# A change to a kernel

A Trainium2 kernel in raw Bass. Each change is traced through the code before it is run; then its result is given, and at the end why.

## The reference

~~~python
import jax, jax.numpy as jnp
from jax import lax
import numpy as np
D_MODEL = 1024
BATCH = 1
SEQ = 256
DEPTH = 2
CHUNK = 64
MEM_LEN = 256
D_MIX = D_MODEL
D_POOL = D_MIX // 4
D_SCONV = (D_MIX - D_POOL) // 2
D_CONF = D_MIX - D_POOL - D_SCONV
POOL_WINDOWS = (2, 4, 8, 16)
N_POOL_GROUPS = len(POOL_WINDOWS)
POOL_GROUP = D_POOL // N_POOL_GROUPS
SCONV_WIDTH = 3
CONF_WIDTH = 31
SPLITS = (D_POOL, D_POOL + D_SCONV, D_POOL + 2 * D_SCONV, D_POOL + 3 * D_SCONV,
          D_POOL + 3 * D_SCONV + D_CONF)
D_IN = D_POOL + 3 * D_SCONV + 2 * D_CONF
N_MEM_HEADS = 4
MEM_HEAD_DIM = D_MODEL // N_MEM_HEADS
D_FF = 2816
N_EXPERTS = 8
TOP_K = 2
D_FF_EXPERT = 3584
N_DENSE = (DEPTH + 1) // 2
N_MOE = DEPTH // 2
EPS = 1e-6
kernel_name = "hybrid_pool_sconv_conformer_moe_trunk"
def rms_norm(x, g):
    xf = x.astype(jnp.float32)
    y = xf * lax.rsqrt(jnp.mean(xf * xf, axis=-1, keepdims=True) + EPS)
    return (y * g.astype(jnp.float32)).astype(x.dtype)
def layer_norm(x, g, b):
    xf = x.astype(jnp.float32)
    mu = jnp.mean(xf, axis=-1, keepdims=True)
    xc = xf - mu
    y = xc * lax.rsqrt(jnp.mean(xc * xc, axis=-1, keepdims=True) + EPS)
    return (y * g.astype(jnp.float32) + b.astype(jnp.float32)).astype(x.dtype)
def causal_depthwise_conv(x, w):
    k, c = w.shape
    return lax.conv_general_dilated(
        x, w[:, None, :].astype(x.dtype), window_strides=(1,), padding=[(k - 1, 0)],
        dimension_numbers=('NWC', 'WIO', 'NWC'), feature_group_count=c)
def multiscale_pool(u, pool_w, pool_scale):
    b, s, _ = u.shape
    uf = u.astype(jnp.float32).reshape(b, s, N_POOL_GROUPS, POOL_GROUP)
    csum = jnp.cumsum(uf, axis=1)
    t = jnp.arange(s, dtype=jnp.int32)
    means = []
    for g, win in enumerate(POOL_WINDOWS):
        cg = csum[:, :, g]
        lagged = jnp.pad(cg, ((0, 0), (win, 0), (0, 0)))[:, :s]
        count = jnp.minimum(t + 1, win).astype(jnp.float32)[None, :, None]
        means.append((cg - lagged) / count)
    pooled = jnp.stack(means, axis=2) - uf
    y = jnp.einsum('bsgc,gcd->bsgd', pooled, pool_w.astype(jnp.float32)).reshape(b, s, D_POOL)
    return (y * pool_scale.astype(jnp.float32)).astype(u.dtype)
def mixer_block(h, w_in, pool_w, pool_scale, sconv_w, conf_w, conf_b, conf_ln_g, conf_ln_b,
                group_norm_g, w_out):
    z = h @ w_in
    u_pool, u_s, gate_b, gate_c, conf_a, conf_gate = jnp.split(z, SPLITS, axis=-1)
    y_a = multiscale_pool(u_pool, pool_w, pool_scale)
    y_b = gate_b * causal_depthwise_conv(gate_c * u_s, sconv_w)
    hc = conf_a * jax.nn.sigmoid(conf_gate)
    hc = causal_depthwise_conv(hc, conf_w) + conf_b
    y_c = jax.nn.silu(layer_norm(hc, conf_ln_g, conf_ln_b))
    y = jnp.concatenate([
        rms_norm(y_a, group_norm_g[:D_POOL]),
        rms_norm(y_b, group_norm_g[D_POOL:D_POOL + D_SCONV]),
        rms_norm(y_c, group_norm_g[D_POOL + D_SCONV:]),
    ], axis=-1)
    return y @ w_out
def memory_cross_attention(h, mem_k, mem_v, w_q, w_o):
    b, s, _ = h.shape
    q = (h @ w_q).reshape(b, s, N_MEM_HEADS, MEM_HEAD_DIM)
    scores = jnp.einsum('bshd,bmhd->bhsm', q, mem_k).astype(jnp.float32) * (MEM_HEAD_DIM ** -0.5)
    probs = jax.nn.softmax(scores, axis=-1).astype(h.dtype)
    o = jnp.einsum('bhsm,bmhd->bshd', probs, mem_v).reshape(b, s, D_MODEL)
    return o @ w_o
def swiglu(h, w_gu, w_down):
    g, u = jnp.split(h @ w_gu, 2, axis=-1)
    return (jax.nn.silu(g) * u) @ w_down
def moe_swiglu(h, w_router, w_gu, w_down):
    b, s, d = h.shape
    t = h.reshape(b * s, d)
    logits = (t @ w_router).astype(jnp.float32)
    top_vals, top_idx = lax.top_k(logits, TOP_K)
    top_w = jax.nn.softmax(top_vals, axis=-1)
    gates = jnp.sum(jax.nn.one_hot(top_idx, N_EXPERTS, dtype=jnp.float32) * top_w[..., None], axis=1)
    gates = gates.astype(t.dtype)
    out = jnp.zeros_like(t)
    for e in range(N_EXPERTS):
        out = out + gates[:, e:e + 1] * swiglu(t, w_gu[e], w_down[e])
    return out.reshape(b, s, d)
def setup_inputs(seed: int = 0) -> dict:
    key = jax.random.key(seed)
    ks = jax.random.split(key, 32)
    def nrm(k, shape, scale):
        return jax.random.normal(k, shape, dtype=jnp.float32) * scale
    def gain(k, shape):
        return 1.0 + 0.1 * jax.random.normal(k, shape, dtype=jnp.float32)
    L = DEPTH
    return {
        'x': nrm(ks[0], (BATCH, SEQ, D_MODEL), 1.0),
        'mem': nrm(ks[1], (BATCH, MEM_LEN, D_MODEL), 1.0),
        'mix_norm_g': gain(ks[2], (L, D_MODEL)),
        'w_in': nrm(ks[3], (L, D_MODEL, D_IN), D_MODEL ** -0.5),
        'pool_w': nrm(ks[4], (L, N_POOL_GROUPS, POOL_GROUP, POOL_GROUP), POOL_GROUP ** -0.5),
        'pool_scale': gain(ks[5], (L, D_POOL)),
        'sconv_w': nrm(ks[6], (L, SCONV_WIDTH, D_SCONV), SCONV_WIDTH ** -0.5),
        'conf_w': nrm(ks[7], (L, CONF_WIDTH, D_CONF), CONF_WIDTH ** -0.5),
        'conf_b': nrm(ks[8], (L, D_CONF), 0.02),
        'conf_ln_g': gain(ks[9], (L, D_CONF)),
        'conf_ln_b': nrm(ks[10], (L, D_CONF), 0.02),
        'group_norm_g': gain(ks[11], (L, D_MIX)),
        'w_out': nrm(ks[12], (L, D_MIX, D_MODEL), D_MIX ** -0.5),
        'mem_norm_g': gain(ks[13], (D_MODEL,)),
        'w_mem_kv': nrm(ks[14], (D_MODEL, 2 * D_MODEL), D_MODEL ** -0.5),
        'xattn_norm_g': gain(ks[15], (L, D_MODEL)),
        'w_q': nrm(ks[16], (L, D_MODEL, D_MODEL), D_MODEL ** -0.5),
        'w_o': nrm(ks[17], (L, D_MODEL, D_MODEL), D_MODEL ** -0.5),
        'ffn_norm_g': gain(ks[18], (L, D_MODEL)),
        'w_gu_dense': nrm(ks[19], (N_DENSE, D_MODEL, 2 * D_FF), D_MODEL ** -0.5),
        'w_down_dense': nrm(ks[20], (N_DENSE, D_FF, D_MODEL), D_FF ** -0.5),
        'w_router': nrm(ks[21], (N_MOE, D_MODEL, N_EXPERTS), D_MODEL ** -0.5),
        'w_gu_moe': nrm(ks[22], (N_MOE, N_EXPERTS, D_MODEL, 2 * D_FF_EXPERT), D_MODEL ** -0.5),
        'w_down_moe': nrm(ks[23], (N_MOE, N_EXPERTS, D_FF_EXPERT, D_MODEL), D_FF_EXPERT ** -0.5),
        'final_norm_g': gain(ks[24], (D_MODEL,)),
    }
def reference(x, mem, mix_norm_g, w_in, pool_w, pool_scale, sconv_w, conf_w, conf_b, conf_ln_g,
              conf_ln_b, group_norm_g, w_out, mem_norm_g, w_mem_kv, xattn_norm_g, w_q, w_o,
              ffn_norm_g, w_gu_dense, w_down_dense, w_router, w_gu_moe, w_down_moe, final_norm_g):
    b, m, _ = mem.shape
    mem_k, mem_v = jnp.split(rms_norm(mem, mem_norm_g) @ w_mem_kv, 2, axis=-1)
    mem_k = mem_k.reshape(b, m, N_MEM_HEADS, MEM_HEAD_DIM)
    mem_v = mem_v.reshape(b, m, N_MEM_HEADS, MEM_HEAD_DIM)
    for l in range(DEPTH):
        x = x + mixer_block(rms_norm(x, mix_norm_g[l]), w_in[l], pool_w[l], pool_scale[l], sconv_w[l],
                            conf_w[l], conf_b[l], conf_ln_g[l], conf_ln_b[l], group_norm_g[l], w_out[l])
        x = x + memory_cross_attention(rms_norm(x, xattn_norm_g[l]), mem_k, mem_v, w_q[l], w_o[l])
        h = rms_norm(x, ffn_norm_g[l])
        if l % 2 == 0:
            x = x + swiglu(h, w_gu_dense[l // 2], w_down_dense[l // 2])
        else:
            x = x + moe_swiglu(h, w_router[l // 2], w_gu_moe[l // 2], w_down_moe[l // 2])
    return rms_norm(x, final_norm_g)
_drawn_inputs = setup_inputs
def setup_inputs(seed=0):
    import zlib
    import numpy as np
    out = dict(_drawn_inputs(seed))
    spreads = {}
    factors = {'xattn_norm_g': 2.779}
    for name, (base, spread) in spreads.items():
        noise = np.random.default_rng([zlib.crc32(name.encode()), seed]).standard_normal(out[name].shape)
        drawn = base * np.exp(spread * noise) if base else spread * noise
        out[name] = __import__('jax').numpy.asarray(drawn.astype(out[name].dtype))
    for name, factor in factors.items():
        out[name] = (out[name] * factor).astype(out[name].dtype)
    return out
~~~

## The kernel

This version passes the check below. Parts that the changes do not touch are left out, as marked.

~~~python
from contextlib import ExitStack
import concourse.bass as bass
from concourse import mybir
ALU = mybir.AluOpType
ACT = mybir.ActivationFunctionType
AX = mybir.AxisListType
F32 = mybir.dt.float32
F32R = mybir.dt.float32r
I32 = mybir.dt.int32
U32 = mybir.dt.uint32
P = 128
D = 1024
S = 256
NT = S // P
KD = D // P
EPS = 1e-6
NPOOL, NSC, NCONF = 2, 3, 3
NZ = NPOOL + 3 * NSC + 2 * NCONF
TAPS, SCTAPS = 31, 3
# ... lines 20 to 23 left out
E = 8
FE = 3584
CE = FE // 512
SLOTS = 128
PIECE = 2048
RAW = 7
SPLIT = 3
AHEAD = SPLIT - 1
AHEAD_E = SPLIT
C_ID, C_ONE, C_TRI, C_IOTA, C_INV = 0, 128, 256, 384, 512
C_IOTA8 = C_INV + 2 * S
C_MEAN = C_IOTA8 + 8
C_ALL = C_MEAN + 128
ROWS = {}
_at = 0
for _name, _n in (("pool_scale", 2 * NPOOL), ("sconv_w", 2 * SCTAPS * NSC), ("conf_b", 2 * NCONF),
                  ("conf_ln_g", 2 * NCONF), ("conf_ln_b", 2 * NCONF), ("group_norm_g", 2 * KD)):
    ROWS[_name] = _at
# ... lines 42 to 48 stand in the diff
    out = {}
    for m in range(layer + 1):
        for name, pieces, chunks in (("win", N_WIN, len(WIN_CHUNKS)), ("kv", N_KV * (m == 0), 4 * (m == 0)),
                                     ("wout", N_SQ, 4), ("wq", N_SQ, 2), ("wo", N_SQ, 2),
# ... lines 53 to 55 left out
            q += pieces
            n += chunks
    out["end"] = (q, n)
    return out
# ... lines 60 to 73 stand in the diff
    return (0 if j == 0 else 3 * j - 1) + (kind == "up")
def trunk(nc, x, mem, mix_norm_g, w_in, pool_w, pool_scale, sconv_w, conf_w, conf_b, conf_ln_g,
          conf_ln_b, group_norm_g, w_out, mem_norm_g, w_mem_kv, xattn_norm_g, w_q, w_o, ffn_norm_g,
          w_gu_dense, w_down_dense, w_router, w_gu_moe, w_down_moe, final_norm_g, table, out):
    with ExitStack() as ctx:
        def sb(name, shape, dt=F32, scope=ctx):
            return scope.enter_context(nc.sbuf_tensor(name, shape, dt))
# ... lines 81 to 85 left out
        res = sb("res", [P, NT, D])
# ... lines 87 to 90 left out
        cst = sb("cst", [P, C_ALL])
        rows = sb("rows", [P, 3, P])
        par = sb("par", [P, NROW + 2 * NCW])
# ... lines 94 to 98 left out
        ident, ones = cst[:, C_ID:C_ID + P], cst[:, C_ONE:C_ONE + P]
# ... lines 100 to 107 left out
        hpad = sb("hpad", [P, NCONF, TAPS - 1 + S], scope=dense)
        upad = sb("upad", [P, NPOOL, 16 + S], scope=dense)
        win2 = sb("win2", [P, NPOOL, 16 + S], scope=dense)
        win4 = sb("win4", [P, NPOOL, 16 + S], scope=dense)
# ... lines 112 to 131 left out
        prod = [sb(f"prod{i}", [P, 512], scope=moe) for i in range(2)]
# ... lines 133 to 159 left out
        bank = [ctx.enter_context(nc.psum_tensor(f"bank{i}", [P, 512], F32)) for i in range(8)]
        pair = ((bank[0], bank[1]), (bank[2], bank[3]))
        scr = xn[:, :, :].rearrange("p t d -> p (t d)").rearrange("p (b s) -> p b s", s=S)
        z_sq = scr
# ... lines 164 to 169 stand in the diff
        used = sem("used")
        pair_free = [sem(f"pair_free{i}") for i in range(2)]
        s_x = [sem(f"x_in{t}") for t in range(NT)]
        s_mem, s_cst, s_rows, s_wr, s_pw = (sem(n) for n in ("mem_in", "cst_in", "rows_in", "wr_in", "poolw_in"))
        conf_silu = sem("conf_silu")
        ffn_half = sem("ffn_first_half")
        group_a, out_half = sem("out_pool_sconv"), sem("out_first_half")
        diags, conv_pe, conv_act = sem("diags"), sem("conv_pe"), sem("conv_act")
# ... lines 178 to 180 left out
        pads = sem("pads_zeroed")
        bd_zero = sem("pool_bd_zeroed")
        par_t = sem("par_transposed")
        par_c = sem("par_copied")
        norm_ss, norm_sd, norm_x = sem("norm_ss"), sem("norm_sd"), sem("norm_x")
        norm_t, norm_hi, norm_lo = sem("norm_t"), sem("norm_hi"), sem("norm_lo")
        mix_dve, mix_act, mix_pe, mix_pool = sem("mix_dve"), sem("mix_act"), sem("mix_pe"), sem("mix_pool")
# ... lines 188 to 191 left out
        chain = sem("dve_chain")
# ... lines 193 to 206 left out
        def kn(w, rows0, nk, c0, n):
            return w[rows0:rows0 + nk * P, c0:c0 + n].rearrange("(k p) n -> p k n", p=P)
        def dense_stream():
            for layer in range(2):
                for b0, nb in WIN_CHUNKS[:-1]:
                    for half in range(2):
                        yield kn(w_in[layer], half * 512, 4, b0 * P, 512)
                yield kn(w_in[layer], 0, KD, 0, P)
                if layer == 0:
                    for c in range(4):
                        for half in range(2):
                            yield kn(w_mem_kv, half * 512, 4, c * 512, 512)
                for i in range(4):
                    yield kn(w_out[layer], i * 256, 2, 0, D)
                for w in (w_q[layer], w_o[layer]):
# ... lines 222 to 304 left out
        def _(pool):
# ... lines 306 to 313 left out
            for name, src in (("pool_scale", pool_scale), ("conf_b", conf_b), ("conf_ln_g", conf_ln_g),
                              ("conf_ln_b", conf_ln_b), ("group_norm_g", group_norm_g)):
                src = src.rearrange("l (b p) -> (l b) p", p=P)
                pool.dma_start(rows[ROWS[name]:ROWS[name] + src.shape[0], 0, :], src).then_inc(s_rows, 16)
            src = sconv_w.rearrange("l k (b p) -> (l k b) p", p=P)
            pool.dma_start(rows[ROWS["sconv_w"]:ROWS["sconv_w"] + src.shape[0], 0, :], src).then_inc(s_rows, 16)
            for layer in range(2):
                src = conf_w[layer].rearrange("k (b p) -> (k b) p", p=P)
# ... lines 322 to 327 left out
            nc.gpsimd.memset(win16[:, :], 0.0).then_inc(pads, 1)
# ... lines 329 to 336 left out
            pool.wait_ge(pads, 1)
            steps = [0]
            def link(ins):
                steps[0] += 1
                ins.then_inc(pchain, 1)
                pool.wait_ge(pchain, steps[0])
            pool.wait_ge(s_cst, 16)
            for layer in range(2):
# ... lines 345 to 352 stand in the diff
                link(nc.gpsimd.tensor_tensor(win8[:, H:], win4[:, 1, H:], win4[:, 1, H - 4:H - 4 + S], ALU.add))
                link(nc.gpsimd.tensor_tensor(win16[:, H:], win8[:, H:], win8[:, H - 8:H - 8 + S], ALU.add))
                inv = cst[:, C_INV:C_INV + 2 * S].rearrange("p (b s) -> p b s", b=2)
# ... lines 356 to 359 left out
                nc.gpsimd.tensor_tensor(z[:, 0:NPOOL, :], z[:, 0:NPOOL, :], upad[:, :, H:],
                                        ALU.subtract).then_inc(mix_pool, 1)
# ... lines 362 to 369 left out
        def _(act):
# ... lines 371 to 373 left out
            def preload(function):
                c = next(unread)
                nc.scalar.activation(small[:, c:c + 1], eps_col, function)
            qn = [0]
            def hi_upto(q):
                while qn[0] <= q:
                    split_hi(act, qn[0], SIZES[qn[0]] if qn[0] < MOE0 else PIECE)
                    qn[0] += 1
            def norm(n, src=res, landed=None, last_adds=None):
                preload(ACT.Sqrt)
                for c in range(2):
                    if last_adds is not None:
                        act.wait_ge(added, last_adds + (c + 1))
                    elif landed is None:
                        act.wait_ge(res_added, 2 * (n - 2) + c + 1)
                    elif c == 0:
                        act.wait_ge(landed, 16)
                    cols = slice(c * 512, (c + 1) * 512)
                    nc.scalar.activation(xn[:, 0, cols], src[:, 0, cols], ACT.Square,
                                         accum_out=part[:, 0, c:c + 1]).then_inc(squared, 1)
                act.wait_ge(norm_ss, n + 1)
                nc.scalar.activation(sd, ss, ACT.Sqrt, scale=1.0 / D, bias=eps_col).then_inc(norm_sd, 1)
            def norm_split(n):
                for g in range(2):
                    for t in range(NT):
                        act.wait_ge(norm_t, 4 * n + 2 * g + t + 1)
                        nc.scalar.activation(act_hi[:, 4 * g:4 * g + 4, t * P:(t + 1) * P],
                                             bank[4 + 2 * g + t][:, :].rearrange("p (k s) -> p k s", k=4),
                                             ACT.Copy).then_inc(norm_hi, 1)
# ... lines 403 to 405 left out
            for layer in range(2):
                q0, n0 = BASE[layer]["win"]
                norm_i = 0 if layer == 0 else 4
                if layer:
                    norm(4)
# ... lines 411 to 455 stand in the diff
                def pe_(name):
                    act.wait_ge(mix_pe, step(MIX_PE, name, layer))
                def sconv_squares():
                    d("sconv_y")
                    nc.scalar.activation(z_sq[:, 2:5, :], z[:, 2:5, :], ACT.Square).then_inc(mix_act, 1)
                def sconv_root():
                    pe_("sconv_ssq")
                    nc.scalar.activation(stat[:, 4, :], bank[4][:, 0:S], ACT.Sqrt, scale=1.0 / 384,
                                         bias=eps_col).then_inc(mix_act, 1)
                def pool_squares():
                    d("pool_y")
                    nc.scalar.activation(z_sq[:, 0:2, :], z[:, 0:2, :], ACT.Square).then_inc(mix_act, 1)
                def group_hi(name, b0, b1):
                    d("y_" + name)
                    nc.scalar.activation(act_hi[:, b0:b1, :], z[:, b0:b1, :], ACT.Copy).then_inc(mix_act, 1)
                def pool_root():
# ... lines 472 to 477 stand in the diff
                    for c in range(4):
                        n = n0 + c
                        hi_upto(q0 + 2 * c + 1 + AHEAD)
# ... lines 481 to 483 left out
                        act.wait_ge(used, q0 + 2 * c + 2)
# ... lines 485 to 495 left out
                        ins.then_inc(pair_free[n % 2], 1)
                        if c == 0:
                            sconv_squares()
                            preload(ACT.Sqrt)
# ... lines 500 to 515 stand in the diff
                                         bias=par[:, cb:cb + 1]).then_inc(conv_act, 1)
                hi_upto(q0 + 3)
                preload(ACT.Sqrt)
                d("centred")
                nc.scalar.activation(z_sq[:, 5:8, :], conf, ACT.Square).then_inc(mix_act, 1)
                pe_("var")
                nc.scalar.activation(stat[:, 1, :], bank[5][:, 0:S], ACT.Sqrt, scale=1.0 / 384,
                                     bias=eps_col).then_inc(mix_act, 1)
                preload(ACT.Silu)
                def conf_hi(b):
                    gg = ROWS["group_norm_g"] + layer * KD + 5 + b
                    act.wait_ge(conf_silu, layer * NCONF + b + 1)
                    nc.scalar.activation(act_hi[:, 5 + b, :], z[:, 11 + b, :], ACT.Copy,
                                         scale=par[:, gg:gg + 1]).then_inc(mix_act, 1)
# ... lines 530 to 548 left out
                q0, n0 = BASE[layer]["wq"]
# ... lines 550 to 648 left out
        def _(dve):
            steps = [0]
            def done(ins):
                steps[0] += 1
                ins.then_inc(chain, 1)
                return steps[0]
# ... lines 655 to 701 left out
            def add_chunks(q0, n0):
                for c in range(2):
# ... lines 704 to 708 left out
                    last = square(res, c)
# ... lines 710 to 715 left out
            for layer in range(2):
                conf = z[:, 11:14, :]
                q0, n0 = BASE[layer]["win"]
                norm_i = 0
                if layer:
                    norm_i = 4
# ... lines 722 to 727 left out
                if layer == 0:
                    dve.wait_ge(par_t, 1)
                    nc.vector.tensor_copy(par[:, 0:NROW], bank[4][:, 0:NROW])
                    nc.vector.tensor_copy(par[:, NROW:NROW + NCW], bank[4][:, P:P + NCW])
                    nc.vector.tensor_copy(par[:, NROW + NCW:], bank[4][:, 2 * P:2 * P + NCW]).then_inc(par_c, 1)
                chunk_out(n0)
                chunk_out(n0 + 1)
                dve.wait_ge(pads, 1)
                dve.wait_ge(par_c, 1)
# ... lines 737 to 762 stand in the diff
                    for _ in range(n):
                        next(taps, None)
                def pieces_with_taps(first, last, n):
                    for q in range(first, last + 1):
                        lo_upto(q + AHEAD)
                        some_taps(n)
# ... lines 769 to 775 stand in the diff
                    for k in range(SCTAPS):
                        for b in range(NSC):
                            acc = z[:, 2 + b, :]
                            col = ROWS["sconv_w"] + (layer * SCTAPS + k) * NSC + b
# ... lines 780 to 782 left out
                            else:
                                dve.wait_ge(chain, sc_at[b])
# ... lines 785 to 787 left out
                    dve.wait_ge(chain, sc_at[-1])
                    nc.vector.tensor_tensor(z[:, 2:5, :], z[:, 2:5, :], z[:, 5:8, :], ALU.mult).then_inc(mix_dve, 1)
                def pool_y():
                    dve.wait_ge(mix_pe, step(MIX_PE, "pool", layer))
                    for b in range(NPOOL):
                        c = ROWS["pool_scale"] + layer * NPOOL + b
                        ins = nc.vector.tensor_scalar(z[:, b, :], bank[6][:, b * S:(b + 1) * S], par[:, c:c + 1],
                                                      None, ALU.mult)
                    ins.then_inc(mix_dve, 1)
                def normalised(sd_name, row, blocks):
                    a(sd_name)
                    link(nc.vector.reciprocal(stat[:, row, :], stat[:, row, :]))
                    for k in blocks:
                        c = ROWS["group_norm_g"] + layer * KD + k
                        ins = nc.vector.scalar_tensor_tensor(out=z[:, k, :], in0=z[:, k, :], scalar=par[:, c:c + 1],
                                                             in1=stat[:, row, :], op0=ALU.mult, op1=ALU.mult)
                    ins.then_inc(mix_dve, 1)
                if layer == 0:
# ... lines 806 to 811 left out
                    pool_y()
                    pieces_with_taps(q1 + 4, q1 + 5, 6)
                    normalised("sconv_sd", 4, (2, 3, 4))
# ... lines 815 to 828 stand in the diff
                    nc.vector.tensor_tensor(act_lo[:, b0:b1, :], z[:, b0:b1, :],
# ... lines 830 to 851 stand in the diff
                    nc.vector.scalar_tensor_tensor(out=act_lo[:, 5 + b, :], in0=z[:, 11 + b, :], scalar=par[:, c:c + 1],
                                                   in1=act_hi[:, 5 + b, :].bitcast(F32), op0=ALU.mult,
                                                   op1=ALU.subtract).then_inc(mix_dve, 1)
# ... lines 855 to 857 left out
                for c in range(2):
# ... lines 859 to 861 left out
                    else:
                        dve.wait_ge(used, q0 + N_SQ)
                    cols = slice(c * 512, (c + 1) * 512)
                    for t in range(NT):
                        nc.vector.scalar_tensor_tensor(out=res[:, t, cols], in0=pair[n % 2][t][:, :],
                                                       scalar=group_rstd[:, t:t + 1], in1=res[:, t, cols], op0=ALU.mult,
                                                       op1=ALU.add).then_inc(pair_free[n % 2] if t else res_added, 1)
                    dve.wait_ge(pair_free[n % 2], n // 2 + 1)
                    last = square(res, c)
# ... lines 871 to 1001 left out
                    def product(c):
                        dve.wait_ge(used, before + (MOE0 + (0 if c == 0 else 6 * c - 2) + 4))
                        dve.wait_ge(m_sil, it * CE + (c + 1))
                        nc.vector.tensor_tensor(prod[c % 2][:, :], pair[c % 2][1][:, :], sil[c % 2][:, :],
                                                ALU.mult).then_inc(m_prod, 1)
# ... lines 1007 to 1064 left out
        def _(pe):
            mm = nc.tensor.matmul
            def norm_transpose(n):
                for g in range(2):
                    for t in range(NT):
                        pe.wait_ge(norm_x, 4 * n + 2 * g + t + 1)
                        for k in range(4):
                            kk = 4 * g + k
                            ins = nc.tensor.transpose(bank[4 + 2 * g + t][:, k * P:(k + 1) * P],
                                                      xn[:, t, kk * P:(kk + 1) * P], ident)
                        ins.then_inc(norm_t, 1)
# ... lines 1076 to 1079 left out
            def columns(q, banks, k0, nk, nb, first, last):
                hi, lo = take(q, nk)
                for b in range(nb):
                    dst = banks[b // 2][:, (b % 2) * S:(b % 2) * S + S]
                    cols = slice(b * P, (b + 1) * P)
                    for k in range(nk):
                        begin = first and k == 0 and b % 2 == 0
                        end = last and k == nk - 1
                        mm(dst, hi[:, k, cols], act_hi[:, k0 + k, :], start=begin, stop=False, skip_group_check=True)
                        mm(dst, hi[:, k, cols], act_lo[:, k0 + k, :], start=False, stop=False, skip_group_check=True)
                        ins = mm(dst, lo[:, k, cols], act_hi[:, k0 + k, :], start=False, stop=end,
                                 skip_group_check=True)
                ins.then_inc(used, 1)
# ... lines 1093 to 1101 left out
            def free_pair(n):
                if n >= 2:
                    pe.wait_ge(pair_free[n % 2], n // 2)
            def product(q0, n0, chunks, how, norm_i=None):
                for c in range(chunks):
                    n = n0 + c
                    free_pair(n)
                    for half in range(2):
                        q = q0 + 2 * c + half
                        if norm_i is not None and c == 0:
                            pe.wait_ge(norm_lo, 4 * norm_i + 2 * half + 2)
                        if how == "columns":
                            columns(q, pair[n % 2], 4 * half, 4, 4, half == 0, half == 1)
                        else:
                            tokens(q, pair[n % 2], 4 * half, half == 0, half == 1)
            pe.wait_ge(s_cst, 16)
            norm_transpose(0)
            for layer in range(2):
# ... lines 1120 to 1140 stand in the diff
                    ins.then_inc(mix_pe, 1)
                def pool_product():
                    pe.wait_ge(mix_pool, layer + 1)
                    pe.wait_ge(s_pw, 16 * 8)
                    for b in range(NPOOL):
                        ins = mm(bank[6][:, b * S:(b + 1) * S], pool_bd[:, layer * NPOOL + b, :], z[:, b, :],
                                 start=True, stop=True)
                    ins.then_inc(mix_pe, 1)
                def sconv_sum():
                    pe.wait_ge(mix_act, step(MIX_ACT, "sconv_sq", layer))
                    col_sum(bank[4][:, 0:S], z_sq, (2, 3, 4))
# ... lines 1152 to 1157 stand in the diff
                    pool_product()
                    product(q1 + 2, n1 + 1, 1, "columns")
                    sconv_sum()
                    product(q1 + 4, n1 + 2, 1, "tokens")
# ... lines 1162 to 1176 stand in the diff
                    for c in range(2):
                        if first:
                            free_pair(n + c)
                        w = slice(c * 512, (c + 1) * 512)
                        for t in range(NT):
                            dst = pair[(n + c) % 2][t][:, :]
# ... lines 1183 to 1187 left out
                        if k == 4:
                            ins.then_inc(group_a, 1)
                        elif c == 0 and k == KD - 1:
                            ins.then_inc(out_half, 1)
# ... lines 1192 to 1206 stand in the diff
                for t in range(NT):
                    for b in (5, 6, 7):
                        ins = mm(bank[4][:, t:t + 1], z_sq[:, b, t * P:(t + 1) * P], ones[:, 0:1], start=b == 5,
                                 stop=b == 7)
                ins.then_inc(mix_pe, 1)
                pe.wait_ge(mix_dve, step(MIX_DVE, "lo_conf2", layer))
                out_rows(q0 + 3, 0, (6, 7), n0 + 2, last=True).then_inc(used, 1)
                norm_i += 2 if layer == 0 else 1
                norm_transpose(norm_i)
                q0, n0 = BASE[layer]["wq"]
                product(q0, n0, 2, "columns", norm_i)
                for n in (n0, n0 + 1):
                    pe.wait_ge(pair_free[n % 2], n // 2 + 1)
# ... lines 1220 to 1417 left out
~~~

## The check

Each version is built for the chip and then run in the instruction-level simulator with its race detector on. The run must end, and the outputs must be finite and agree with the reference within bounds. A version can fail by a data race, a semaphore race, a deadlock, NaN or inf, wrong values, a read of memory that it has not written, or a refusal by the build. The simulator fills memory that was never written with NaN and refuses most reads of bytes that still belong to an earlier tile.

## Change 1, to the kernel above

~~~diff
--- before.py
+++ after.py
@@ -42,7 +42,7 @@
     _at += _n
 NROW = _at
 NCW = TAPS * NCONF
-WIN_CHUNKS = ((13, 4), (9, 4), (5, 4), (1, 4), (0, 1))
+WIN_CHUNKS = ((13, 4), (9, 4), (0, 4), (5, 4), (4, 1))
 N_WIN, N_KV, N_SQ, N_FFN = 9, 8, 4, 3 * NF
 def layer_base(layer):
     q = n = 0
@@ -60,14 +60,18 @@
 BASE = (layer_base(0), layer_base(1))
 MOE0 = BASE[1]["end"][0]
 NE_PIECE = 6 * CE
-MIX_DVE = ("prod", "sconv_y", "pool_y", "y_sconv", "y_pool", "lo_pool", "lo_sconv", "conv", "centred",
-           "scaled0", "scaled1", "scaled2", "lo_conf0", "lo_conf1", "lo_conf2")
-MIX_ACT = ("sconv_sq", "sconv_sd", "pool_sq", "pool_sd", "hi_pool", "hi_sconv", "conf_sq", "conf_sd",
-           "hi_conf0", "hi_conf1", "hi_conf2", "rms_sq", "rms_sd")
-MIX_PE = ("pool", "sconv_ssq", "pool_ssq", "mean", "var", "rms_ssq")
-CONV_PE = ((), (2,))
+CONF_DVE = ("conv", "centred", "scaled0", "scaled1", "scaled2", "lo_conf0", "lo_conf1", "lo_conf2")
+CONF_ACT = ("conf_sq", "conf_sd", "hi_conf0", "hi_conf1", "hi_conf2", "rms_sq", "rms_sd")
+MIX_DVE = (("prod", "sconv_y", "pool_y", "y_sconv", "y_pool", "lo_pool", "lo_sconv") + CONF_DVE,
+           ("prod", "pool_y", "sconv_y", "y_pool", "y_sconv", "lo_pool", "lo_sconv") + CONF_DVE)
+MIX_ACT = (("sconv_sq", "sconv_sd", "pool_sq", "pool_sd", "hi_pool", "hi_sconv") + CONF_ACT,
+           ("pool_sq", "pool_sd", "sconv_sq", "sconv_sd", "hi_pool", "hi_sconv") + CONF_ACT)
+MIX_PE = (("pool", "sconv_ssq", "pool_ssq", "mean", "var", "rms_ssq"),
+          ("pool", "pool_ssq", "sconv_ssq", "mean", "var", "rms_ssq"))
+CONV_PE = ((), ((2, 0), (1, 19)))
+CONV_FULL, CONV_PART = 2, 1
 def step(steps, name, layer):
-    return layer * len(steps) + steps.index(name) + 1
+    return sum(len(steps[m]) for m in range(layer)) + steps[layer].index(name) + 1
 def ffn_piece(kind, j):
     if kind == "down":
         return 3 * (j + 1) + 1 if j < NF - 1 else 3 * NF - 1
@@ -164,6 +168,10 @@
         halves = [t[:, b, h * P:(h + 1) * P] for t, bs in ((stat, (5, 6, 7, 0, 1, 2)), (z, (14, 15, 16)), (scr, (5, 6, 7)))
                   for b in bs for h in range(2)]
         diag = [diag_more[:, i, :] for i in range(4)] + [rows[:, i, :] for i in range(3)] + halves
+        DIAG_WIN = len(diag)
+        diag += [t[:, :, :].rearrange("p b s -> p (b s)")[:, i * P:(i + 1) * P] for t in (win2, win4, upad)
+                 for i in range(4)]
+        conv_taps_pe = [[(b, k) for b, k0 in CONV_PE[m] for k in range(k0, TAPS)] for m in range(2)]
         raw_in = [sem(f"raw_in{i}") for i in range(RAW)]
         hi_done = sem("hi_done")
         lo_done = sem("lo_done")
@@ -345,8 +353,8 @@
                 if layer:
                     load_gain(5)
                 n0 = BASE[layer]["win"][1]
-                for n in (n0 + 3, n0 + 4):
-                    pool.wait_ge(pair_free[n % 2], n // 2 + 1)
+                n = n0 + 2
+                pool.wait_ge(pair_free[n % 2], n // 2 + 1)
                 H = 16
                 link(nc.gpsimd.tensor_tensor(win2[:, :, H:], upad[:, :, H:], upad[:, :, H - 1:H - 1 + S], ALU.add))
                 link(nc.gpsimd.tensor_tensor(win4[:, :, H:], win2[:, :, H:], win2[:, :, H - 2:H - 2 + S], ALU.add))
@@ -411,45 +419,15 @@
                 norm_split(norm_i)
                 taps_made = [0]
                 def diagonals(n):
-                    b, = CONV_PE[layer]
-                    for k in range(taps_made[0], min(taps_made[0] + n, TAPS)):
-                        if k == 0:
+                    for i in range(taps_made[0], min(taps_made[0] + n, len(conv_taps_pe[layer]))):
+                        b, k = conv_taps_pe[layer][i]
+                        if i == 0:
                             act.wait_ge(mix_dve, step(MIX_DVE, "prod", layer))
+                        if i == DIAG_WIN:
+                            act.wait_ge(mix_pool, layer + 1)
                         col = NROW + layer * NCW + k * NCONF + b
-                        nc.scalar.activation(diag[k], ident, ACT.Copy, scale=par[:, col:col + 1]).then_inc(diags, 1)
+                        nc.scalar.activation(diag[i], ident, ACT.Copy, scale=par[:, col:col + 1]).then_inc(diags, 1)
                         taps_made[0] += 1
-                for c, (b0, nb) in enumerate(WIN_CHUNKS):
-                    n = n0 + c
-                    last = q0 + (2 * c + 1 if c < 4 else 8)
-                    hi_upto(last + AHEAD)
-                    if c == 0:
-                        preload(ACT.Sigmoid)
-                    act.wait_ge(used, last + 1)
-                    lo_bank, hi_bank = pair[n % 2]
-                    if c == 0:
-                        nc.scalar.activation(z[:, b0, :], lo_bank[:, 0:S], ACT.Copy)
-                        nc.scalar.activation(z[:, b0 + 1, :], lo_bank[:, S:2 * S], ACT.Sigmoid)
-                        nc.scalar.activation(z[:, b0 + 2:b0 + 4, :], hi_bank[:, :].rearrange("p (b s) -> p b s", s=S),
-                                             ACT.Sigmoid).then_inc(pair_free[n % 2], 1)
-                    elif c == 3:
-                        nc.scalar.activation(upad[:, 1, 16:], lo_bank[:, 0:S], ACT.Copy)
-                        nc.scalar.activation(z[:, b0 + 1, :], lo_bank[:, S:2 * S], ACT.Copy)
-                        nc.scalar.activation(z[:, b0 + 2:b0 + 4, :], hi_bank[:, :].rearrange("p (b s) -> p b s", s=S),
-                                             ACT.Copy).then_inc(pair_free[n % 2], 1)
-                    elif nb == 4:
-                        nc.scalar.activation(z[:, b0:b0 + 2, :], lo_bank[:, :].rearrange("p (b s) -> p b s", s=S),
-                                             ACT.Copy)
-                        nc.scalar.activation(z[:, b0 + 2:b0 + 4, :], hi_bank[:, :].rearrange("p (b s) -> p b s", s=S),
-                                             ACT.Copy).then_inc(pair_free[n % 2], 1)
-                    else:
-                        nc.scalar.activation(upad[:, 0, 16:], lo_bank[:, 0:S], ACT.Copy).then_inc(pair_free[n % 2], 1)
-                    if c == 0:
-                        act.wait_ge(pads, 1)
-                    if CONV_PE[layer] and c >= 1:
-                        diagonals(8 if c < 4 else TAPS * NCONF)
-                    if layer == 0 and c == 0:
-                        act.wait_ge(norm_t, 4)
-                        norm(1, v, s_mem)
                 conf = z[:, 11:14, :]
                 def d(name):
                     act.wait_ge(mix_dve, step(MIX_DVE, name, layer))
@@ -472,6 +450,39 @@
                     pe_("pool_ssq")
                     nc.scalar.activation(stat[:, 3, :], bank[5][:, 0:S], ACT.Sqrt, scale=1.0 / 256,
                                          bias=eps_col).then_inc(mix_act, 1)
+                for c, (b0, nb) in enumerate(WIN_CHUNKS):
+                    n = n0 + c
+                    last = q0 + (2 * c + 1 if c < 4 else 8)
+                    hi_upto(last + AHEAD)
+                    if c == 0:
+                        preload(ACT.Sigmoid)
+                    if layer and c == 4:
+                        pool_squares()
+                    act.wait_ge(used, last + 1)
+                    lo_bank, hi_bank = pair[n % 2]
+                    if c == 0:
+                        nc.scalar.activation(z[:, b0, :], lo_bank[:, 0:S], ACT.Copy)
+                        nc.scalar.activation(z[:, b0 + 1, :], lo_bank[:, S:2 * S], ACT.Sigmoid)
+                        nc.scalar.activation(z[:, b0 + 2:b0 + 4, :], hi_bank[:, :].rearrange("p (b s) -> p b s", s=S),
+                                             ACT.Sigmoid).then_inc(pair_free[n % 2], 1)
+                    elif c == 2:
+                        nc.scalar.activation(upad[:, :, 16:], lo_bank[:, :].rearrange("p (b s) -> p b s", s=S), ACT.Copy)
+                        nc.scalar.activation(z[:, b0 + 2:b0 + 4, :], hi_bank[:, :].rearrange("p (b s) -> p b s", s=S),
+                                             ACT.Copy).then_inc(pair_free[n % 2], 1)
+                    elif nb == 4:
+                        nc.scalar.activation(z[:, b0:b0 + 2, :], lo_bank[:, :].rearrange("p (b s) -> p b s", s=S),
+                                             ACT.Copy)
+                        nc.scalar.activation(z[:, b0 + 2:b0 + 4, :], hi_bank[:, :].rearrange("p (b s) -> p b s", s=S),
+                                             ACT.Copy).then_inc(pair_free[n % 2], 1)
+                    else:
+                        nc.scalar.activation(z[:, b0, :], lo_bank[:, 0:S], ACT.Copy).then_inc(pair_free[n % 2], 1)
+                    if c == 0:
+                        act.wait_ge(pads, 1)
+                    if c >= 1:
+                        diagonals(9 if c < 4 else TAPS * NCONF)
+                    if layer == 0 and c == 0:
+                        act.wait_ge(norm_t, 4)
+                        norm(1, v, s_mem)
                 if layer == 0:
                     norm_split(1)
                     q0, n0 = BASE[0]["kv"]
@@ -500,16 +511,15 @@
                         elif c == 2:
                             pool_root()
                 else:
+                    pool_root()
                     hi_upto(BASE[layer]["wout"][0] + SPLIT - 1)
                     sconv_squares()
-                    preload(ACT.Sqrt)
                     sconv_root()
-                    pool_squares()
-                    pool_root()
                     group_hi("pool", 0, 2)
                 q0, n0 = BASE[layer]["wout"]
                 group_hi("sconv", 2, 5)
-                for b in CONV_PE[layer]:
+                if CONV_PE[layer]:
+                    b = CONV_FULL
                     cb = ROWS["conf_b"] + layer * NCONF + b
                     act.wait_ge(conv_pe, 1)
                     nc.scalar.activation(z[:, 11 + b, :], bank[7][:, 0:S], ACT.Identity,
@@ -737,26 +747,25 @@
                 ins = nc.vector.tensor_tensor(hpad[:, :, TAPS - 1:], conf, z[:, 14:17, :], ALU.mult)
                 ins.then_inc(mix_dve, 1)
                 dve.wait_ge(mix_dve, step(MIX_DVE, "prod", layer))
-                conv_blocks = [b for b in range(NCONF) if b not in CONV_PE[layer]]
+                todo = [(k, b) for k in range(TAPS) for b in range(NCONF) if (b, k) not in conv_taps_pe[layer]]
                 def conv_taps():
-                    for k in range(TAPS):
-                        for b in conv_blocks:
-                            acc = z[:, 11 + b, :]
-                            src = hpad[:, b, k:k + S]
-                            col = NROW + layer * NCW + k * NCONF + b
-                            w = par[:, col:col + 1]
-                            if k == 0:
-                                cb = ROWS["conf_b"] + layer * NCONF + b
-                                ins = nc.vector.tensor_scalar(acc, src, w, par[:, cb:cb + 1], ALU.mult, ALU.add)
-                            else:
-                                dve.wait_ge(chain, conv_at[b])
-                                ins = nc.vector.scalar_tensor_tensor(out=acc, in0=src, scalar=w, in1=acc,
-                                                                     op0=ALU.mult, op1=ALU.add)
-                            if (k, b) == (TAPS - 1, conv_blocks[-1]):
-                                ins.then_inc(mix_dve, 1)
-                            else:
-                                conv_at[b] = done(ins)
-                            yield
+                    for k, b in todo:
+                        acc = z[:, 11 + b, :]
+                        src = hpad[:, b, k:k + S]
+                        col = NROW + layer * NCW + k * NCONF + b
+                        w = par[:, col:col + 1]
+                        if k == 0:
+                            cb = ROWS["conf_b"] + layer * NCONF + b
+                            ins = nc.vector.tensor_scalar(acc, src, w, par[:, cb:cb + 1], ALU.mult, ALU.add)
+                        else:
+                            dve.wait_ge(chain, conv_at[b])
+                            ins = nc.vector.scalar_tensor_tensor(out=acc, in0=src, scalar=w, in1=acc, op0=ALU.mult,
+                                                                 op1=ALU.add)
+                        if (k, b) == todo[-1] and not CONV_PE[layer]:
+                            ins.then_inc(mix_dve, 1)
+                        else:
+                            conv_at[b] = done(ins)
+                        yield
                 conv_at = [0] * NCONF
                 taps = conv_taps()
                 def some_taps(n):
@@ -769,7 +778,7 @@
                 def a(name):
                     dve.wait_ge(mix_act, step(MIX_ACT, name, layer))
                 def short_conv():
-                    for n in (n0 + 2, n0 + 3):
+                    for n in (n0 + 3, n0 + 4):
                         chunk_out(n)
                     link(nc.vector.tensor_tensor(spad[:, :, SCTAPS - 1:], z[:, 8:11, :], z[:, 2:5, :], ALU.mult))
                     sc_at = [0] * NSC
@@ -815,14 +824,12 @@
                     pieces_with_taps(q1 + 6, q1 + 6, 6)
                     normalised("pool_sd", 3, (0, 1))
                 else:
-                    pieces_with_taps(q0 + 4, q0 + 6, 8)
-                    pieces_with_taps(q0 + 7, q0 + 7, 4)
+                    pieces_with_taps(q0 + 4, q0 + 7, 7)
+                    pool_y()
+                    pieces_with_taps(q0 + 8, q0 + 8, 3)
                     short_conv()
-                    pieces_with_taps(q0 + 8, q0 + 8, 5)
-                    pool_y()
+                    normalised("pool_sd", 3, (0, 1))
                     normalised("sconv_sd", 4, (2, 3, 4))
-                    some_taps(2)
-                    normalised("pool_sd", 3, (0, 1))
                 q0, n0 = BASE[layer]["wout"]
                 for name, b0, b1 in (("pool", 0, 2), ("sconv", 2, 5)):
                     a("hi_" + name)
@@ -830,22 +837,32 @@
                                             act_hi[:, b0:b1, :].bitcast(F32), ALU.subtract).then_inc(mix_dve, 1)
                 lo_upto(q0 + 2)
                 some_taps(TAPS * NCONF)
+                if CONV_PE[layer]:
+                    dve.wait_ge(conv_act, 1)
+                    dve.wait_ge(chain, max(conv_at))
+                    nc.vector.tensor_tensor(z[:, 11 + CONV_PART, :], bank[7][:, S:2 * S], z[:, 11 + CONV_PART, :],
+                                            ALU.add).then_inc(mix_dve, 1)
                 lo_upto(q0 + 3)
                 dve.wait_ge(mix_pe, step(MIX_PE, "mean", layer))
                 nc.vector.tensor_tensor(conf, conf, bank[6][:, 0:S].rearrange("p (a s) -> p a s", a=1).broadcast_to(
                     [P, NCONF, S]), ALU.subtract).then_inc(mix_dve, 1)
-                for c in range(2):
-                    n = n0 + c
-                    cols = slice(c * 512, (c + 1) * 512)
-                    dve.wait_ge(group_a, 2 * layer + c + 1)
-                    for t in range(NT):
-                        ins = nc.vector.tensor_tensor(res[:, t, cols], pair[n % 2][t][:, :], res[:, t, cols], ALU.add)
-                    ins.then_inc(pair_free[n % 2], 1)
+                def add_group_a():
+                    for c in range(2):
+                        n = n0 + c
+                        cols = slice(c * 512, (c + 1) * 512)
+                        dve.wait_ge(group_a, 2 * layer + c + 1)
+                        for t in range(NT):
+                            ins = nc.vector.tensor_tensor(res[:, t, cols], pair[n % 2][t][:, :], res[:, t, cols], ALU.add)
+                        ins.then_inc(pair_free[n % 2], 1)
+                if layer == 0:
+                    add_group_a()
                 a("conf_sd")
                 link(nc.vector.reciprocal(stat[:, 2, :], stat[:, 1, :]))
                 for b in range(NCONF):
                     nc.vector.tensor_tensor(z[:, 11 + b, :], z[:, 11 + b, :], stat[:, 2, :],
                                             ALU.mult).then_inc(mix_dve, 1)
+                if layer:
+                    add_group_a()
                 for b in range(NCONF):
                     c = ROWS["group_norm_g"] + layer * KD + 5 + b
                     a(f"hi_conf{b}")
@@ -1120,21 +1137,6 @@
                 norm_i = 0 if layer == 0 else 4
                 if layer:
                     norm_transpose(4)
-                q0, n0 = BASE[layer]["win"]
-                product(q0, n0, 1, "columns", norm_i)
-                product(q0 + 2, n0 + 1, 1, "columns")
-                if layer == 0:
-                    pe.wait_ge(s_rows, 16 * 8)
-                    nc.tensor.transpose(bank[4][:, 0:NROW], rows[0:NROW, 0, :], ident[0:NROW, 0:NROW])
-                    nc.tensor.transpose(bank[4][:, P:P + NCW], rows[0:NCW, 1, :], ident[0:NCW, 0:NCW])
-                    nc.tensor.transpose(bank[4][:, 2 * P:2 * P + NCW], rows[0:NCW, 2, :],
-                                        ident[0:NCW, 0:NCW]).then_inc(par_t, 1)
-                product(q0 + 4, n0 + 2, 2, "columns")
-                if layer == 0:
-                    pe.wait_ge(par_c, 1)
-                    norm_transpose(1)
-                free_pair(n0 + 4)
-                columns(q0 + 8, pair[(n0 + 4) % 2], 0, KD, 1, True, True)
                 def col_sum(dst, src, blocks, by=ones):
                     for i, b in enumerate(blocks):
                         ins = mm(dst, by, src[:, b, :], start=i == 0, stop=i == len(blocks) - 1)
@@ -1152,6 +1154,23 @@
                 def pool_sum():
                     pe.wait_ge(mix_act, step(MIX_ACT, "pool_sq", layer))
                     col_sum(bank[5][:, 0:S], z_sq, (0, 1))
+                q0, n0 = BASE[layer]["win"]
+                product(q0, n0, 1, "columns", norm_i)
+                product(q0 + 2, n0 + 1, 1, "columns")
+                if layer == 0:
+                    pe.wait_ge(s_rows, 16 * 8)
+                    nc.tensor.transpose(bank[4][:, 0:NROW], rows[0:NROW, 0, :], ident[0:NROW, 0:NROW])
+                    nc.tensor.transpose(bank[4][:, P:P + NCW], rows[0:NCW, 1, :], ident[0:NCW, 0:NCW])
+                    nc.tensor.transpose(bank[4][:, 2 * P:2 * P + NCW], rows[0:NCW, 2, :],
+                                        ident[0:NCW, 0:NCW]).then_inc(par_t, 1)
+                product(q0 + 4, n0 + 2, 2, "columns")
+                if layer:
+                    pool_product()
+                else:
+                    pe.wait_ge(par_c, 1)
+                    norm_transpose(1)
+                free_pair(n0 + 4)
+                columns(q0 + 8, pair[(n0 + 4) % 2], 0, KD, 1, True, True)
                 if layer == 0:
                     q1, n1 = BASE[0]["kv"]
                     product(q1, n1, 1, "columns", 1)
@@ -1162,15 +1181,15 @@
                     pool_sum()
                     product(q1 + 6, n1 + 3, 1, "tokens")
                 else:
-                    b, = CONV_PE[layer]
-                    for k in range(TAPS):
-                        pe.wait_ge(diags, k + 1)
-                        ins = mm(bank[7][:, 0:S], diag[k], hpad[:, b, k:k + S], start=k == 0, stop=k == TAPS - 1)
-                        if k == 22:
-                            pool_product()
+                    pool_sum()
+                    for i, (b, k) in enumerate(conv_taps_pe[layer]):
+                        first = (b, k) in CONV_PE[layer]
+                        dst = bank[7][:, 0:S] if b == CONV_FULL else bank[7][:, S:2 * S]
+                        pe.wait_ge(diags, i + 1)
+                        ins = mm(dst, diag[i], hpad[:, b, k:k + S], start=first, stop=k == TAPS - 1)
+                        if k == TAPS - 1 and b == CONV_FULL:
                             sconv_sum()
                     ins.then_inc(conv_pe, 1)
-                    pool_sum()
                 q0, n0 = BASE[layer]["wout"]
                 def out_rows(q, at, blocks, n, first=False, last=False):
                     hi, lo = take(q, 2)
@@ -1192,15 +1211,25 @@
                     return ins
                 pe.wait_ge(mix_dve, step(MIX_DVE, "lo_pool", layer))
                 out_rows(q0, 0, (0, 1), n0, first=True).then_inc(used, 1)
+                def mean():
+                    pe.wait_ge(mix_dve, step(MIX_DVE, "conv", layer))
+                    if CONV_PE[layer]:
+                        pe.wait_ge(conv_act, 1)
+                    col_sum(bank[6][:, 0:S], z, (11, 12, 13), cst[:, C_MEAN:C_MEAN + P])
+                def var():
+                    pe.wait_ge(mix_act, step(MIX_ACT, "conf_sq", layer))
+                    col_sum(bank[5][:, 0:S], z_sq, (5, 6, 7))
+                if layer:
+                    mean()
                 pe.wait_ge(mix_dve, step(MIX_DVE, "lo_sconv", layer))
                 out_rows(q0 + 1, 0, (2, 3), n0).then_inc(used, 1)
-                pe.wait_ge(mix_dve, step(MIX_DVE, "conv", layer))
-                if CONV_PE[layer]:
-                    pe.wait_ge(conv_act, 1)
-                col_sum(bank[6][:, 0:S], z, (11, 12, 13), cst[:, C_MEAN:C_MEAN + P])
+                if layer:
+                    var()
+                else:
+                    mean()
                 out_rows(q0 + 2, 0, (4,), n0, last=True)
-                pe.wait_ge(mix_act, step(MIX_ACT, "conf_sq", layer))
-                col_sum(bank[5][:, 0:S], z_sq, (5, 6, 7))
+                if layer == 0:
+                    var()
                 pe.wait_ge(mix_dve, step(MIX_DVE, "lo_conf0", layer))
                 out_rows(q0 + 2, 1, (5,), n0 + 2, first=True).then_inc(used, 1)
                 pe.wait_ge(mix_act, step(MIX_ACT, "rms_sq", layer))
~~~

### Trace

1. Hunks in order.
- `WIN_CHUNKS` becomes ((13,4),(9,4),(0,4),(5,4),(4,1)): it sets which w_in columns each chunk covers.
- Step tables become per layer. CONV_PE[1] is ((2,0),(1,19)), and `step` sums lengths.
- `diag` gains 12 views over win2, win4 and upad. `conv_taps_pe` is new.
- Pool waits for `pair_free` of chunk n0+2 only.
- ACT: the `diagonals` loop changes and the win loop moves down. Chunk 2 writes upad and z[2:4], chunk 4 writes z[4], and `pool_squares` is early in layer 1.
- ACT: `pool_root` goes first in layer 1, and `conv_act` is for block 2.
- DVE: a `todo` list of taps, `short_conv` on chunks 3 and 4, a new layer-1 order, an add from bank7 columns S:2S, and `add_group_a` moved.
- PE: win products move after the helpers, `pool_product` comes earlier, two tap groups share bank7, and `mean` and `var` move in layer 1.

2. Block coverage. The chunks give 13..16, 9..12, 0..3, 5..8 and 4, so each of the 17 blocks appears once. `N_WIN` = 9 pieces: 4 chunks of 2, plus 1. Counts close.

3. Do the weights streamed match those chunks? The stream says `for b0, nb in WIN_CHUNKS[:-1]:` with `yield kn(w_in[layer], half * 512, 4, b0 * P, 512)`.
- Chunk 0 loads columns 1664..2175, chunk 1 loads 1152..1663, chunk 2 loads 0..511, and chunk 3 loads 640..1151. All follow the new table.
- The ninth piece is the separate line `yield kn(w_in[layer], 0, KD, 0, P)`. With `kn(w, rows0, nk, c0, n)` this is rows 0..1023, columns 0..127, which is block 0.
- The diff has no hunk there, so the ninth piece is still block 0.

4. Who consumes the ninth piece? PE runs `columns(q0 + 8, pair[(n0 + 4) % 2], 0, KD, 1, True, True)`, so bank columns 0:S hold h @ w_in[:, 0:128]. ACT then does `nc.scalar.activation(z[:, b0, :], lo_bank[:, 0:S], ACT.Copy)` with b0 = 4.
- z[4] should be w_in columns 512..639, the third block of `u_s` (D_POOL = 256, so u_s is blocks 2..4). It receives pool block 0 instead.
- Before the change b0 was 0 and the constant 0 was right.
- `short_conv` multiplies z[8:11] by z[2:5], so 128 of 384 short-conv channels are wrong, in both layers. The values are finite and of similar scale. The group's RMS norm does not remove the mismatch, and w_out mixes those channels into all of res. No later printed line rewrites z[4] with the proper block.

5. Could something fail earlier, such as the diag space? Existing views: 4 + 3 + (6+3+3)*2 = 31, so DIAG_WIN = 31. Added 12 gives 43. Layer-1 PE taps: 31 for block 2 and 12 (k = 19..30) for block 1, which is 43. A flattened win2 partition row has 2*272 = 544 elements and the slices use 512. At i = 31, ACT waits `mix_pool` >= 2. That value comes from Pool's subtract, which reads upad and follows the linked reads of win2 and win4; lines 356 to 359 are left out.

6. Are the other diag regions free? z[14:17] is read by "prod", which ACT waits for at i = 0. scr 5..7 (xn) was transposed before the win products whose `used` count ACT awaits. `conf_sq` rewrites scr 5..7 only after ACT waited `conv_pe`. Early `pool_squares` writes scr 0 and 1, which are not diag regions. Closed.

7. Deadlock in layer 1 around the early pool path?
- ACT frees n0+2, and that meets Pool's wait. PE finishes q0+7 and then runs `pool_product`.
- DVE has split lo through q0+9 with `pieces_with_taps(q0 + 4, q0 + 7, 7)` (AHEAD = 2), then does `pool_y`.
- ACT at c = 4 waits `pool_y`. Before that, `hi_upto` reaches q0+10, whose three-deep slot can need only piece q0+7. PE used that one before `pool_product`.
- PE's chunk 4 needs n0+2 freed and the lo of q0+8, both earlier. `pool_sum` needs `pool_sq`, which ACT issues before its `used` wait. No cycle.

8. Do table orders match issue order in layer 1? DVE issues pool_y, sconv_y, y_pool, y_sconv. ACT issues pool_sq, pool_sd, sconv_sq, sconv_sd, then hi. PE issues pool, pool_ssq, sconv_ssq. All match. `step` adds layer 0's length of 15 for DVE (7 + 8), the same as before.

9. Bank7 groups. (2,0) has start True and (2,30) stops; then (1,19) starts at columns S:2S. The Trainium skill's PSUM page says a start clears the written bits of the whole bank and not the data. The first group is already complete, so its sum stays. DVE reads the second half after `conv_act`, which follows `conv_pe`, so PE is finished and ACT's read of the bank is complete. DVE also waits `max(conv_at)` before adding onto z[12]. Block 1 taps 0..18 are on DVE and 19..30 on PE, so each tap counts once.

10. Moved `mean` and `var`. `mean` waits "conv" and `conv_act`. DVE reaches "conv" after `lo_upto(q0 + 2)`, which needs only win piece 8 used. Its later `lo_upto(q0 + 3)` needs piece q0 used, and `out_rows(q0, ...)` precedes `mean`. `var` waits `conf_sq`, and ACT's `hi_upto(q0 + 3)` needs the same piece. `add_group_a` waits group_a from `out_rows(q0 + 2, 0, (4,))`, which PE issues after `var`, so DVE's earlier `conf_sd` wait is met. The n0+2 pair is freed before `lo_conf0`. Closed.

11. Layer 0 upad. ACT writes both upad blocks at c = 2, after `act.wait_ge(pads, 1)` at c = 0. Pool's wait on n0+2 covers that write, since the `pair_free` increment is on the later ACT copy in the strict FIFO. Pool writes z[0:2], while chunks 2 to 4 write z[2:9], which is disjoint.

12. Ranking. No race, hang or refusal follows from the printed lines; the left-out Pool lines and `chunk_out` body are the remaining unknowns there. The fault of steps 3 and 4 holds on every schedule: the ninth weight piece is hard-coded to column 0 while its result goes to block 4. The run should end with finite outputs that disagree with the reference.

Verdict before the run: it gives wrong values (chance of passing: 3 in 100).

### Result

The version gave wrong values.

~~~text
output 0 (1, 256, 1024): relative error 5.476e-01 (under 2e-2 is asked for); farthest at (0, 60, 874): -1.6419153213500977 for 1.443611979484558
~~~

## Trying a fix

Steps 3 and 4 found this fault: the relative error of 5.476e-01 on output 0, against the 2e-2 asked for, is what block 4 computed from columns 0 to 127 gives. The ninth piece's line in `dense_stream` has to take its column from the last entry of `WIN_CHUNKS`.

~~~diff
--- before.py
+++ after.py
@@ -220,5 +220,5 @@
                     for half in range(2):
                         yield kn(w_in[layer], half * 512, 4, b0 * P, 512)
-                yield kn(w_in[layer], 0, KD, 0, P)
+                yield kn(w_in[layer], 0, KD, WIN_CHUNKS[-1][0] * P, P)
                 if layer == 0:
                     for c in range(4):
~~~

The ninth piece then loads columns 512 to 639, which is the block that chunk 4 copies into z[4], in both layers. Its shape and piece count stay as they were, so no wait or slot changes. What remains is a second fault that the wrong values could have hidden, such as a numerical slip in the two tap groups of bank 7; the run itself ended without a race. Chance of passing: 92 in 100.

The patched version passed the check.

The run confirms the edited line: the outputs now agree with the reference, and the check passes with its race detector on; the patched version was not run on a chip. The patch cures the fault. It adds no wait and gives up no part of the change. The column now follows the table, and the printed loader lines show no second constant of this kind. The moved `mean`, `var` and `pool_product` passed only together with the other hunks, so none of them is proven alone.

## Why change 1 failed

The rule comes from the code: a streamed piece must hold the columns of the block where its product is stored. Before the change the last entry of `WIN_CHUNKS` was (0, 1), so the separate constant 0 agreed with the table by value alone, and nothing tied the two together. A chip would load the same wrong columns, so it would be harmed too (not run).

The trace in hindsight. The verdict was right, and steps 3 and 4 decided it. The recount holds: 31 old diagonal views plus 12 make 43, matching 31 + 12 PE taps, and the chunks cover 17 blocks. Steps 7 and 10 lean on the left-out split code for the three-deep slots, and steps 5 and 11 on Pool lines that are partly left out. The patched version's pass settles the doubts about deadlock, NaN and the two tap groups of bank 7 in the simulator only; it does not settle ordering on a chip.

To carry over. When a table that assigns weight columns to chunks is reordered, compare every loader entry with the place where its product is stored, including any entry written as a separate constant outside the loop over the table.
